# A change to a kernel

A Trainium2 kernel in raw Bass. Each change is traced through the code before it is run; then its result is given, and at the end why.

## The inputs

From the reference program:

~~~python
D_MODEL = 2048
BATCH = 1
SEQ = 256
DEPTH = 1
PLE_DIM = 256
MIX_WIDTH = D_MODEL
HG_KEY = 128
HG_VAL = 128
HG_WIDTH = MIX_WIDTH // 2
HG_HEADS = HG_WIDTH // HG_KEY
ATT_HEAD_DIM = 128
ATT_WIDTH = MIX_WIDTH - HG_WIDTH
ATT_HEADS = ATT_WIDTH // ATT_HEAD_DIM
DILATED_BRANCHES = ((128, 1), (512, 4), (2048, 16))
ATT_BLOCK = 128
CHUNK = 64
D_FF = 5632
CONV_WIDTH = 3
EPS = 1e-6
IN_SIZES = (HG_WIDTH, HG_WIDTH, HG_WIDTH, HG_WIDTH, ATT_WIDTH, ATT_WIDTH, ATT_WIDTH)
IN_COLS = sum(IN_SIZES)
Q_BLOCK = 128
MIX_WIDTH_2 = D_MODEL
DIFF_HEADS = 4
DIFF_QK_DIM = 128
DIFF_V_DIM = 2 * DIFF_QK_DIM
DIFF_WIDTH = DIFF_HEADS * DIFF_V_DIM
GMLP_CHUNK = 128
GMLP_GROUPS = 8
GMLP_GROUP_DIM = 128
GMLP_WIDTH = GMLP_GROUPS * GMLP_GROUP_DIM
IN_DIM = 3 * DIFF_HEADS * 2 * DIFF_QK_DIM // 2 * 2 // 2 * 1 + 0
IN_DIM = 2 * (DIFF_HEADS * 2 * DIFF_QK_DIM) + DIFF_WIDTH + 2 * GMLP_WIDTH
NUM_BUCKETS = 32
MAX_DISTANCE = 128
FFN_HIDDEN = ((8 * D_MODEL // 3 + 255) // 256) * 256
def setup_inputs(seed=0):
    out = dict(first_inputs(seed))
    for name, value in second_inputs(seed + 1).items():
        if name != "x":
            out[name + "_2"] = value
    return out
def setup_inputs(seed=0):
    import zlib
    import numpy as np
    out = dict(_drawn_inputs(seed))
    spreads = {}
    factors = {'conv_b': 2.922,
     'ffn_norm_g_2': 2.906,
     'lambda_q1_2': 5.532,
     'lambda_k2_2': 64.0,
     'subln_g_2': 3.622,
     'gmlp_ln_g_2': 5.632,
     'gmlp_ln_b_2': 23.254,
     'gmlp_b_2': 4.703}
    for name, (base, spread) in spreads.items():
        noise = np.random.default_rng([zlib.crc32(name.encode()), seed]).standard_normal(out[name].shape)
        drawn = base * np.exp(spread * noise) if base else spread * noise
        out[name] = __import__('jax').numpy.asarray(drawn.astype(out[name].dtype))
    for name, factor in factors.items():
        out[name] = (out[name] * factor).astype(out[name].dtype)
    return out
~~~

## The kernel

This version passes the check below. Parts that the changes do not touch are left out, as marked.

~~~python
import itertools
from contextlib import ExitStack
import concourse.bass as bass
import numpy as np
from concourse import mybir
ALU = mybir.AluOpType
ACT = mybir.ActivationFunctionType
AX = mybir.AxisListType
F32 = mybir.dt.float32
F32R = mybir.dt.float32r
U32 = mybir.dt.uint32
P = 128
# ... lines 13 to 31 left out
HALVES = {"out1": 10, "down1": 36, "down1b": 38, "pg1": 40, "out2": 54, "down2": 80, "down2b": 80, "pg2": 80}
# ... lines 33 to 35 left out
H_AFTER = {"out1": "up", "down1": "pg1", "pg1": "in2", "out2": "glu", "down2": "pg2", "pg2": "out"}
# ... lines 37 to 41 left out
SEVEN = {"down2": (3, 5, 7, 9, 11, 13, 15, 17), "down2b": (3, 5, 7, 9, 11, 13, 15, 17)}
SEVEN_BEFORE = {"down2": 0, "down2b": 8}
# ... lines 44 to 51 left out
PHASES = [("in1", 7, 8, 4), ("out1", 2, 8, 4), ("pe1", 1, 2, 1), ("up", 11, 8, 4), ("down1", 1, 22, 11),
          ("down1b", 1, 22, 11), ("pe2", 1, 2, 1), ("pg1", 2, 8, 4), ("in2", 5, 8, 4), ("out2", 2, 8, 4),
          ("glu", 11, 8, 4), ("down2", 1, 22, 11), ("down2b", 1, 22, 11), ("pg2", 2, 8, 4)]
OUT_PIECES = [(0, 0, 1024), (0, 1024, 1024), (1, 0, 512), (1, 512, 512), (1, 1024, 512)]
FIRST_HALVES = 5
RAW = 4
# ... lines 58 to 74 left out
def stream_plan():
    plan, chunk, group, used = {}, 0, 0, [0] * RAW
    last = [None] * RAW
    for name, iters, body, per in PHASES:
        uses = [len(range(s, body, RAW)) for s in range(RAW)]
        back = [[RAW] * body for _ in range(2)]
        for i in range(iters):
            for j in range(body):
                c = chunk + i * body + j
# ... lines 84 to 86 left out
        plan[name] = dict(iters=iters, body=body, per=per, chunk=chunk, group=group,
                          used=list(used), uses=uses, back=back)
        chunk += iters * body
        group += 2 * IN1_ROWS if name == "in1" else 0
        used = [u + iters * n for u, n in zip(used, uses)]
    return plan
def two_blocks_program(nc: bass.Bass, t: dict, out: bass.AP):
    plan = stream_plan()
    ctx = ExitStack()
    with ctx:
# ... lines 97 to 99 left out
        def sem(name):
            if name not in sems:
                sems[name] = ctx.enter_context(nc.semaphore(name))
            return sems[name]
# ... lines 104 to 146 left out
        at = 0
# ... lines 148 to 210 left out
        sums_high = {"down2": xa_r[:, 0:1536], "down2b": ff_r[:, 0:1536]}
        form_slots = {"down2": [xw(1536 + 1024 * n, 1024) for n in range(2)], "down2b": [ffw(1536 + 1024 * n, 1024) for n in range(2)]}
        form_factors = {"down2": [xa_r[:, 1536 + 1024 * n:1536 + 1024 * (n + 1)] for n in range(2)],
                        "down2b": [ff_r[:, 1536 + 1024 * n:1536 + 1024 * (n + 1)] for n in range(2)]}
        first_product = {"down2": xw(3584, 512), "down2b": ffw(3584, 512)}
        product_sums = {ph: [form_slots[ph][0][:, 0:512], form_slots[ph][0][:, 512:1024]] for ph in SEVEN}
# ... lines 217 to 267 left out
        def chunk_no(ph, i, j):
            return plan[ph]["chunk"] + i * plan[ph]["body"] + j
        def seven_no(ph, c):
            return SEVEN_BEFORE[ph] + SEVEN[ph].index(c)
        def tile_step(first):
            return FORM_STEP if 4 * FORM_TILES[0] <= first < 4 * FORM_TILES[-1] else 1
        def landed_count(ph, j):
            return (plan[ph]["used"][j % RAW] + j // RAW + 1) * 16
        def iterations(eng, ph, body, peel=0, unroll=False, tail=0):
            n = plan[ph]["iters"]
# ... lines 278 to 294 left out
        def _(sp):
            def weight(w, k0, nk, c0, n, step=1):
                return w.rearrange("(k p) n -> p k n", p=P)[:, k0:k0 + step * (nk - 1) + 1:step, bass.ds(c0, n)]
            def load(ph, i, j, src, peeled=True):
                pl = plan[ph]
                s = j % RAW
                c = chunk_no(ph, i, j)
# ... lines 302 to 307 left out
            def columns(ph, mats, width, kts=KT, at=None, order=None, peel=0, column=None, after=None):
                def body(i):
                    for j in range(plan[ph]["body"]):
# ... lines 311 to 378 left out
                    at={1: both(put_queries(0), put_queries(2)), 2: both(take_queries(0), take_queries(2)),
                        5: both(put_queries(1), put_queries(3)), 6: both(take_queries(1), take_queries(3))},
                    column=lambda i: 1024 * IN1_ORDER[i], after=lambda i: store_bias() if i == 0 else None)
            def load_row(name, src):
                sp.dma_start(gain_row[name], src.broadcast_to([P, D])).then_inc(sem("gain_row_landed"), 16)
            def load_down_row(i):
                sp.wait_ge(sem("up_low"), plan["up"]["iters"])
                load_row("down1", t["ln_ffn_post"])
            def load_final_row(i):
                if i == 0:
                    sp.wait_ge(sem("chunks_multiplied"), plan["pg2"]["chunk"])
                    load_row("out", t["final_norm_g_2"].rearrange("(o d) -> o d", o=1))
            def put_p(n):
                sp.wait_ge(sem("p_turned"), n)
                sp.dma_start(p_dram, p_turned[n - 1]).then_inc(sem("p_landed"), 16)
            def take_p(n):
                sp.wait_ge(sem("p_landed"), 96 * n - 64)
                for j in range(4):
                    column = bass.AP(p_dram.tensor, p_dram.offset + P * j, [[512, 32], [32 * 512, 4], [1, P]])
                    sp.dma_start(block_rows(p_in[n - 1], j), column).then_inc(sem("p_landed"), 16)
            def load_p(n, src):
                sp.dma_start(p_in[n - 1].rearrange("p (a d) -> p a d", a=2), src).then_inc(sem("p_landed"), 16)
            def load_second_p(i):
                sp.wait_ge(sem("up_product"), plan["up"]["iters"])
                sp.wait_ge(sem("p_landed"), 96)
                load_p(2, t["p_2"][0, 0].rearrange("(a p) d -> p a d", p=P))
            def put_away(ph):
                no = int(ph[-1])
                sp.wait_ge(sem("pe_read"), 4 * no)
                sp.dma_start(embeds_dram[no - 1], pe_out[ph]).then_inc(sem("pe_stored"), 16)
            def spread_bias(i):
                sp.wait_ge(sem("bias_stored"), 16)
                rows = bias_dram[:, 0:S + P - 1].rearrange("h (o c) -> h o c", o=1).broadcast_to([4, P, S + P - 1])
                sp.dma_start(skewed_dram[:, :, 0:S + P - 1], rows).then_inc(sem("bias_stored"), 16)
            def take_back(ph):
                no = int(ph[-1])
                sp.wait_ge(sem("pe_stored"), 16 * no)
                sp.dma_start(pe_back[ph], embeds_dram[no - 1]).then_inc(sem("pe_loaded"), 16)
            def take_first(i):
                sp.wait_ge(sem("chunks_multiplied"), plan["down1"]["chunk"])
                take_back("pe1")
            def take_second():
                sp.wait_ge(sem("h_ready"), H_READY["pg2"] + 4)
                sp.wait_ge(sem("chunks_multiplied"), plan["pg2"]["chunk"])
                take_back("pe2")
            def put_blocks(n):
                sp.wait_ge(sem("blocks_turned"), n + BEFORE_GLU)
                sp.dma_start(turned_dram, block_turned).then_inc(sem("blocks_stored"), 16)
            def take_blocks(n):
                sp.wait_ge(sem("blocks_stored"), n * 16 + 16 * BEFORE_GLU)
                for j in range(4):
                    sp.dma_start(block_rows(staged, j), block_column(turned_dram, j)).then_inc(sem("blocks_loaded"), 16)
            def put_up_blocks(i, gr):
                sp.wait_ge(sem("blocks_turned"), i * 2 + (gr + 1 + IN1_TURNS))
                sp.dma_start(up_turned_dram, up_block_turned).then_inc(sem("blocks_stored"), 16)
            def take_up_blocks(i, gr):
                sp.wait_ge(sem("blocks_stored"), i * 32 + (16 * gr + 16 + 16 * IN1_TURNS))
                for j in range(4):
                    sp.dma_start(block_rows(up_staged, j), block_column(up_turned_dram, j)).then_inc(sem("blocks_loaded"), 16)
            def paired(ph, w, c0, at):
                for j in range(plan[ph]["body"]):
# ... lines 440 to 446 stand in the diff
                sp.wait_ge(sem("forms_low"), e)
                sp.dma_start(forms_dram[:, first:first + 1024] if isinstance(e, int) else forms_dram[:, bass.ds(first, 1024)],
                             forms[:, :].bitcast(F32)).then_inc(sem("forms_stored"), 16)
# ... lines 450 to 456 stand in the diff
                    sp.wait_ge(sem("turned"), TURNED["up"] + 4)
                    sp.wait_ge(sem("rows_squared"), ROWS_SQUARED["up"] + 4)
                    for n in range(3):
                        sp.dma_start(h_dram[n], h_parts[n]).then_inc(sem(f"h_put{min(n, 1)}"), 16)
                else:
                    take_up_blocks(i - 1, 1)
            def take_h(i):
                sp.wait_ge(sem("up_summed1"), plan["up"]["iters"])
                for n in range(3):
                    sp.dma_start(h_parts[n], h_dram[n]).then_inc(sem("h_back"), 16)
            def earlier(f):
                return lambda i: None if isinstance(i, int) and i == 0 else f(i)
            def h_block_dram(ph, q):
                return turned_dram if (ph, q) in (("pg1", 3), ("pg2", 3)) else up_turned_dram
            def put_h_blocks(ph, q):
                n = h_block_no(ph, q)
                sp.wait_ge(sem("blocks_turned"), n + 1)
                sp.wait_ge(sem("blocks_loaded"), 64 * (n - ((ph, q) in (("pg1", 3), ("pg2", 3)))))
                sp.dma_start(h_block_dram(ph, q), h_turned[ph][q]).then_inc(sem("blocks_stored"), 16)
            def take_h_blocks(ph, q):
                sp.wait_ge(sem("blocks_stored"), 16 * (h_block_no(ph, q) + 1))
                if ph == "pg1":
                    sp.wait_ge(sem("blocks_loaded"), 64 * h_block_no(ph, q))
                elif (ph, q) == ("pg2", 3):
                    pass
                elif q and ph != "glu":
                    sp.wait_ge(sem("factor_ready"), FACTOR[ph] + q)
                elif q >= 2:
                    sp.wait_ge(sem("factor_ready"), FACTOR[ph] + q - 1)
                for j in range(4):
                    sp.dma_start(block_rows(h_staged[ph][q], j), block_column(h_block_dram(ph, q), j)) \
                        .then_inc(sem("last_blocks_loaded" if (ph, q) == ("pg2", 3) else "blocks_loaded"), 16)
            def at_step(n, f):
                return lambda i: f() if isinstance(i, int) and i == n else None
            sp.wait_ge(sem("attended"), 1)
            load_p(1, t["p"][0, 0].rearrange("(a p) d -> p a d", p=P))
            load_row("out1", t["ln_mix_post"])
            columns("out1", [(t["w_out"][0], 0), (t["w_out"][0], 512)], 1024, order=OUT_ORDER,
                    at={7: lambda i: put_p(1) if i == 0 else None, 0: lambda i: take_p(1) if i == 1 else None})
            embedding("pe1", t["w_pe"][0])
            columns("up", [(t["w_up"][0], 0), (t["w_up"][0], FF)], 512, peel=2,
                    at={1: earlier(lambda i: put_up_blocks(i - 1, 0)), 2: earlier(lambda i: take_up_blocks(i - 1, 0)),
                        5: earlier(lambda i: put_up_blocks(i - 1, 1)), 6: put_h},
                    after=lambda i: put_away("pe1") if isinstance(i, int) and i == 0 else None)
            w = t["w_down"][0]
            columns("down1", [(w, 0), (w, 512)], 1024, kts=FT,
                    at={1: lambda i: put_up_blocks(plan["up"]["iters"] - 1, 0), 2: lambda i: take_up_blocks(plan["up"]["iters"] - 1, 0),
                        5: lambda i: put_up_blocks(plan["up"]["iters"] - 1, 1), 6: lambda i: take_up_blocks(plan["up"]["iters"] - 1, 1),
                        9: take_h, 11: load_second_p, 13: load_down_row, 14: take_first,
                        19: lambda i: put_p(2), 20: lambda i: take_p(2)})
            columns("down1b", [(w, 1024), (w, 1536)], 1024, kts=FT, at={6: spread_bias})
            embedding("pe2", t["pl_w_up_2"][0])
            columns("pg1", [(t["w_pg"][0], 0), (t["w_pg"][0], 512)], 1024,
                    peel=1,
                    at={4: at_step(0, lambda: put_h_blocks("pg1", 2)),
                        5: lambda i: put_h_blocks("in2", 0) if i else (take_h_blocks("pg1", 2), put_h_blocks("pg1", 3)),
                        6: lambda i: take_h_blocks("in2", 0) if i else take_h_blocks("pg1", 3),
                        7: lambda i: put_h_blocks("in2", 1) if i else put_away("pe2")})
            sp.wait_ge(sem("pe_stored"), 32)
            sp.wait_ge(sem("bias_stored"), 32)
            for hd in range(4):
# ... lines 518 to 521 left out
                .then_inc(sem("bs_landed"), 16)
            sp.wait_ge(sem("mixed_squared"), 16)
            for n, name in enumerate(["gmlp_ln_g_2", "gmlp_ln_b_2"]):
                sp.dma_start(ln_rows[n], t[name].broadcast_to([P, 1024])).then_inc(sem("ln_rows_landed"), 16)
            def put_ws(i):
                if i == 1:
                    sp.wait_ge(sem("ws_turned"), 1)
                    sp.wait_ge(sem("blocks_loaded"), 64 * (h_block_no("in2", 3) + 1))
                    sp.dma_start(up_turned_dram, ws_turned).then_inc(sem("bias_stored"), 16)
            def take_ws(i):
                if i == 1:
                    sp.wait_ge(sem("bias_stored"), 48)
                    for j in range(4):
                        sp.dma_start(block_rows(ws_staged, j), block_column(up_turned_dram, j)).then_inc(sem("bias_landed"), 16)
            def put_maps(n):
                def put(i):
                    if i == 1 + n // 2:
                        sp.wait_ge(sem("blocks_turned"), BEFORE_MAPS + n + 1)
                        sp.wait_ge(sem("blocks_loaded"), 64 * (BEFORE_MAPS + n))
                        sp.dma_start(turned_dram, map_turned).then_inc(sem("blocks_stored"), 16)
                return put
            def take_maps(n):
                def take(i):
                    if i == 1 + n // 2:
                        sp.wait_ge(sem("blocks_stored"), 16 * (BEFORE_MAPS + n + 1))
                        for j in range(4):
                            sp.dma_start(block_rows(map_blocks[n], j), block_column(turned_dram, j)).then_inc(sem("blocks_loaded"), 16)
                return take
            columns("in2", [(t["w_in_2"][0], 0), (t["w_in_2"][0], 512)], 1024, peel=5,
                    at={0: at_step(0, lambda: take_h_blocks("in2", 1)), 1: put_maps(2), 2: both(take_maps(2), put_ws),
                        3: both(at_step(0, lambda: put_h_blocks("in2", 2)), take_ws),
                        4: both(at_step(0, lambda: take_h_blocks("in2", 2)), put_maps(0)),
                        5: both(take_maps(0), put_maps(3)),
                        6: lambda i: (at_step(0, lambda: put_h_blocks("in2", 3))(i), put_maps(1)(i), take_maps(3)(i)),
                        7: both(at_step(0, lambda: take_h_blocks("in2", 3)), take_maps(1))},
                    column=lambda i: 1024 * IN2_ORDER[i])
            def put_units(gr):
                n = BEFORE_UNITS + gr
                sp.wait_ge(sem("blocks_turned"), n + 1)
                sp.wait_ge(sem("blocks_loaded"), 64 * n)
                sp.dma_start(turned_dram, map_turned).then_inc(sem("blocks_stored"), 16)
            def take_units(gr):
                sp.wait_ge(sem("blocks_stored"), 16 * (BEFORE_UNITS + gr + 1))
                for j in range(4):
                    sp.dma_start(block_rows(unit_blocks[gr], j), block_column(turned_dram, j)).then_inc(sem("blocks_loaded"), 16)
            columns("out2", [(t["w_out_2"][0], 0), (t["w_out_2"][0], 512)], 1024, peel=2,
                    at={1: at_step(0, lambda: put_units(0)), 2: at_step(0, lambda: take_units(0)),
                        4: at_step(1, lambda: put_h_blocks("glu", 0)),
                        5: lambda i: put_units(1) if i == 0 else take_h_blocks("glu", 0),
                        6: lambda i: take_units(1) if i == 0 else put_h_blocks("glu", 1),
                        7: at_step(1, lambda: take_h_blocks("glu", 1))})
            def glu_fifth(i):
                if isinstance(i, int) and i == 0:
                    take_h_blocks("glu", 2)
                elif not isinstance(i, int) or i >= 3:
                    put_forms(i - 2)
            columns("glu", [(t["ffn_w1_2"][0], 0), (t["ffn_w3_2"][0], 0)], 512, peel=3,
                    at={4: at_step(0, lambda: put_h_blocks("glu", 2)), 5: glu_fifth,
                        6: lambda i: put_h_blocks("glu", 3) if isinstance(i, int) and i == 0 else put_blocks(i),
                        7: lambda i: take_h_blocks("glu", 3) if isinstance(i, int) and i == 0 else take_blocks(i)})
            w = t["ffn_w2_2"][0]
# ... lines 583 to 589 stand in the diff
                        6: at_step(0, lambda: take_h_blocks("pg2", 3)), 7: load_final_row})
            for no, (a, c0, n) in enumerate(OUT_PIECES):
                sp.wait_ge(sem("out_rows_too"), no + 1)
                sp.dma_start(out[0, a * P:(a + 1) * P, c0:c0 + n], final_rows[:, a, c0:c0 + n]).then_inc(sem("out_stored"), 16)
            sp.wait_ge(sem("out_stored"), 16 * (len(OUT_PIECES) + 1))
        ATT_SCALE = float(P) ** -0.5
        def bank(n, k=1):
            return ps[:, n:n + k, :].rearrange("p b c -> p (b c)")
        def sum_at(name, a, n):
            return tok[:, NORMS[name] + 4 * a + n:NORMS[name] + 4 * a + n + 1]
        def halves(gr):
            return ps[:, 4 * gr:4 * gr + 4, :]
        def block_half(ap, m, u):
            return ap.rearrange("p n (b u m) -> p n b u m", u=2, m=m)[:, :, :, u, :]
        def of_half(ap, a):
            return ap.rearrange("p (n a t) -> p n a t", a=2, t=P)[:, :, a, :]
        def level_half(l, a):
            return e_ring[l % 2][:, 1024 * a:1024 * (a + 1)].rearrange("p (n t) -> p n t", t=P)
        def later_queries(l, n):
            m = 64 >> (l - 1)
            first = e_ring[l % 2][:, n * P + m:(n + 1) * P]
            return bass.AP(first.tensor, first.offset, [list(first.ap[0]), [1024 - m, 2], [2 * m, 64 // m], [1, m]])
        def x_bank(q):
            return 4 + 2 * (q % 2)
        @block.gpsimd
        def _(pool):
            n_pool = [0]
            def then(ins):
                n_pool[0] += 1
                ins.then_inc(sem("pool_order"), 1)
                pool.wait_ge(sem("pool_order"), n_pool[0])
            then(pool.memset(ident[:, :], 0.0))
            pool.affine_select(out=ident[:, :], in_=ident[:, :], compare_op=ALU.not_equal, fill=1.0,
                               base=0, pattern=[[-1, P]], channel_multiplier=1).then_inc(sem("ident_ready"), 1)
            then(pool.memset(mirror, 0.0))
            pool.affine_select(out=mirror, in_=mirror, compare_op=ALU.not_equal, fill=1.0,
                               base=1 - P, pattern=[[1, P]], channel_multiplier=1).then_inc(sem("ident_ready"), 1)
            pool.memset(ones[:, :], 1.0).then_inc(sem("const_ready"), 1)
            pool.memset(eps[:, :], EPS).then_inc(sem("const_ready"), 1)
            pool.wait_ge(sem("rb_landed"), 16)
            for b, a, e in bucket_runs():
                last = pool.tensor_copy(bias_row[0:4, a:e], rb_in[0:4, b:b + 1].broadcast_to([4, e - a]))
            last.then_inc(sem("bias_row_ready"), 1)
            for l in range(7):
                m = 64 >> l
                for a in range(2):
                    half = level_mask[:, l, a, :].rearrange("p (b m) -> p b m", m=m)
                    then(pool.memset(half, 1.0))
                    then(pool.affine_select(out=half, in_=half, compare_op=ALU.is_ge, fill=0.0, base=-m * a,
                                            pattern=[[-2 * m, 64 // m], [0, m]], channel_multiplier=1))
                    then(pool.affine_select(out=half, in_=half, compare_op=ALU.is_ge, fill=0.0, base=m * a + m - 1,
                                            pattern=[[2 * m, 64 // m], [0, m]], channel_multiplier=-1))
            then(pool.memset(reset, 1.0))
            then(pool.memset(reset.rearrange("p (c t) -> p c t", t=CHUNK)[:, :, 0:1], 0.0))
            pool.wait_ge(sem("modulo_ready"), 2)
            then(pool.memset(count, 1.0))
            then(pool.affine_select(out=count[:, 0:P], in_=count[:, 0:P], compare_op=ALU.is_ge, fill=0.0,
                                    base=1 - P, pattern=[[1, P]], channel_multiplier=1))
            for b in range(3):
                then(pool.tensor_tensor(count[:, b * P:(b + 1) * P], count[:, b * P:(b + 1) * P],
                                        modulo if b else mirrored_modulo, ALU.add))
# ... lines 651 to 677 left out
            def glu_lows(i):
# ... lines 679 to 685 left out
                last.then_inc(sem("glu_low"), 1)
# ... lines 687 to 695 left out
        def _(act):
            A = nc.scalar.activation
            def high(ph, i, j):
                pl = plan[ph]
# ... lines 700 to 702 left out
                c = chunk_no(ph, i, j)
                act.wait_ge(sem(f"raw_landed{s}"), (i * pl["uses"][s] + (pl["used"][s] + j // RAW + 1)) * 16)
                if c >= SPLIT if isinstance(c, int) else True:
                    act.wait_ge(sem("chunks_multiplied"), c - SPLIT + 1)
                seven = ph in SEVEN and i == 0 and j in SEVEN[ph]
# ... lines 708 to 713 left out
            def high_halves(ph, i, j):
                pl = plan[ph]
                c = chunk_no(ph, i, j)
                act.wait_ge(sem(f"raw_landed{j % RAW}"), (i * pl["uses"][j % RAW] + (pl["used"][j % RAW] + j // RAW + 1)) * 16)
                if c >= SPLIT:
                    act.wait_ge(sem("chunks_multiplied"), c - SPLIT + 1)
# ... lines 720 to 728 left out
            def mixed_square(name, n, gr, chunks, half):
# ... lines 730 to 735 left out
                act.wait_ge(sem("chunks_multiplied"), chunks)
# ... lines 737 to 770 left out
            def stream(ph, at=None, peel=0, unroll=False, tail=0, started=False, late=False):
                at = at or {}
                last = ph == NPH[-1]
                final = (plan[ph]["iters"] - 1, plan[ph]["body"] - 1)
                def body(i):
                    for j in range(plan[ph]["body"]):
                        if not (last and i == plan[ph]["iters"] - 1 and j + SPLIT >= plan[ph]["body"]) \
# ... lines 778 to 847 left out
            def rows(no, dst, gr, f):
                act.wait_ge(sem("chunks_multiplied"), 8 * IN1_ROWS + 4 * no + 4)
# ... lines 850 to 860 left out
            def query_evacuation(no):
                act.wait_ge(sem("chunks_multiplied"), 8 * IN1_ROWS + 4 * no + 4)
# ... lines 863 to 931 left out
            def done(ph, i, j):
                return chunk_no(ph, i, j) + 1
# ... lines 934 to 938 left out
            def embed_group(ph, n):
# ... lines 940 to 942 left out
                else:
                    act.wait_ge(sem("chunks_multiplied"), chunk_no(ph, 0, n // 2) + 1)
# ... lines 945 to 970 left out
            def up_evacuation(i, gr):
                act.wait_ge(sem("chunks_multiplied"), done("up", i, 4 * gr + 3))
# ... lines 973 to 1001 left out
            def silu_gate(i):
                act.wait_ge(sem("chunks_multiplied"), done("glu", i, 6 if in_turn("glu", i) else 3))
# ... lines 1004 to 1041 left out
            ups = plan["up"]["iters"]
# ... lines 1043 to 1065 left out
            def sigmoid(ph, n):
                act.wait_ge(sem("chunks_multiplied"), done(ph, n // 2, 6 + n if in_turn(ph, n // 2) else 4 * (n % 2) + 3))
# ... lines 1068 to 1081 left out
            def map_evacuation(n):
                act.wait_ge(sem("chunks_multiplied"), done("in2", n // 2, 6 + n if n < 2 else 4 * (n % 2) + 3))
# ... lines 1084 to 1089 left out
            def unit_gelu(gr):
                act.wait_ge(sem("chunks_multiplied"), done("in2", 4, 4 * gr + 3))
# ... lines 1092 to 1102 left out
            def gate_gelu(gr):
                act.wait_ge(sem("chunks_multiplied"), done("in2", 2, 4 * gr + 3))
# ... lines 1105 to 1109 left out
            def diff_values(gr):
                act.wait_ge(sem("chunks_multiplied"), done("in2", 3, 4 * gr + 3))
# ... lines 1112 to 1170 left out
                0: steps({0: lambda: factor_high(0), 1: lambda: row_squares("glu", 1)}),
                2: steps({1: lambda: staged_high("glu", 0)}),
                3: steps({0: lambda: factor_high(1)}),
                4: steps({1: lambda: staged_high("glu", 1)}),
                7: steps({0: lambda: row_squares("glu", 0), 1: lambda: row_squares("glu", 2)})})
# ... lines 1176 to 1179 left out
            glus = plan["glu"]["iters"]
            def copy_first_product(ph):
                act.wait_ge(sem("chunks_multiplied"), chunk_no(ph, 0, SEVEN[ph][-1]) + 1)
                A(first_product[ph], bank(4), ACT.Copy).then_inc(sem("first_product"), 1)
            stream("down2", unroll=True, at={
                2: lambda i: glu_high(glus - 1),
                SEVEN["down2"][-1]: lambda i: copy_first_product("down2")})
            stream("down2b", unroll=True, at={
                4: lambda i: staged_high("pg2", 0),
                12: lambda i: staged_high("pg2", 1),
                SEVEN["down2b"][-1]: lambda i: copy_first_product("down2b")})
# ... lines 1191 to 1195 left out
                1: steps({0: lambda: staged_high("pg2", 2)}),
                3: steps({0: last_staged_high, 1: lambda: sigmoid("pg2", 2)}),
                4: steps({1: lambda: row_squares("out", 2)}),
                6: steps({0: lambda: sigmoid("pg2", 0)}),
                7: steps({0: lambda: (sigmoid("pg2", 1), row_squares("out", 0))})})
            act.wait_ge(sem("h_ready"), H_READY["out"] + 2)
            def last_sigmoid(a):
                A(sigmoids["pg2"][1][:, 512 * a:512 * (a + 1)], bank(2 + a), ACT.Sigmoid).then_inc(sem("last_sigmoid"), 1)
# ... lines 1204 to 1217 left out
            act.wait_ge(sem("chunks_multiplied"), done("pg2", 1, 7))
# ... lines 1219 to 1226 left out
        def _(pe):
# ... lines 1228 to 1264 left out
            def group_free(ph, i, gr):
# ... lines 1266 to 1282 left out
                elif ph == "down1":
                    pe.wait_ge(sem("up_rows"), plan["up"]["iters"] * 2 + (gr - 1))
                elif ph == "glu" and isinstance(i, int) and i == 0:
                    pe.wait_ge(sem("h_ready"), H_READY["glu"] + 3 + gr)
                elif ph in ("glu", "down2"):
                    n = plan["glu"]["iters"] if ph == "down2" else i
# ... lines 1289 to 1291 left out
                elif ph == "down2b":
# ... lines 1293 to 1307 left out
            def last_chunks(x, gr, i, j0):
# ... lines 1309 to 1317 left out
                pe.wait_ge(sem("w_lo_ready"), chunk_no(NPH[-1], i, j0 + 1) + 1)
                part_of(j0 + 1, 0, 2, 2).then_inc(sem("half_multiplied"), 1)
                part_of(j0, 1, 0, 4).then_inc(sem("chunks_multiplied"), 1)
                part_of(j0 + 1, 1, 0, 4).then_inc(sem("chunks_multiplied"), 1)
            def stream(ph, x, ready=None, order=None, at=None, middle=None, tail=0, peel=0, unroll=False, inside=None):
                pl = plan[ph]
                per = pl["per"]
                name, base = ready
                def body(i):
                    for j in range(pl["body"]):
# ... lines 1328 to 1339 left out
                        else:
                            pe.wait_ge(sem("w_lo_ready"), chunk_no(ph, i, j) + 1)
# ... lines 1342 to 1346 left out
                        if opening:
# ... lines 1348 to 1358 left out
                            last.then_inc(sem("chunks_multiplied"), 1)
                            continue
                        if ph == NPH[-1] and i == pl["iters"] - 1 and j >= pl["body"] - 2:
# ... lines 1362 to 1384 left out
                        last.then_inc(sem("chunks_multiplied"), 1)
# ... lines 1386 to 1390 left out
            def eight_products(ph, j, hi, lo):
# ... lines 1392 to 1394 left out
                for a in range(2):
                    for n, k in enumerate(range(first, first + 4 * tile_step(first), tile_step(first))):
                        x, c = g[:, k, :], slice(n * 512, (n + 1) * 512)
                        last = three(2 * gr + a, x[:, a * P:(a + 1) * P], x[:, S + a * P:S + (a + 1) * P], hi[:, c], lo[:, c],
                                     first == 0 and n == 0, j == plan[ph]["body"] - 1 and n == 3)
                return last
            def seven_products(ph, j, hi, lo):
                no, n = seven_no(ph, j), SEVEN[ph].index(j)
                begin, end = n == 0, j == SEVEN[ph][-1]
# ... lines 1404 to 1419 left out
            def landed_forms(ph, n):
                before = len(range(n % 2, len(SEVEN["down2"]), 2)) if ph == "down2b" else 0
                return 16 * (before + n // 2 + 1)
            def paired(ph, name):
                for j in range(plan[ph]["body"]):
                    pe.wait_ge(sem(name), (j // 2 if j in SEVEN[ph] else (EIGHT[j][1] + 3 * tile_step(EIGHT[j][1])) // 4) + 1)
                    pe.wait_ge(sem("w_lo_ready"), chunk_no(ph, 0, j) + 1)
                    products = seven_products if j in SEVEN[ph] else eight_products
                    products(ph, j, w_hi[j % SPLIT][:, :], w_lo[j % SPLIT][:, :]).then_inc(sem("chunks_multiplied"), 1)
            def embedding(ph, after, turned):
                no = int(ph[-1])
                pe.wait_ge(sem("p_ready"), no)
                for j in range(2):
                    pe.wait_ge(sem("w_lo_ready"), chunk_no(ph, 0, j) + 1)
# ... lines 1434 to 1448 left out
                    last.then_inc(sem("chunks_multiplied"), 1)
# ... lines 1450 to 1645 left out
            paired("down2", "glu_low")
            paired("down2b", "glu_low")
            stream("pg2", xa, ("factor_ready", FACTOR["pg2"]), unroll=True)
        @block.vector
        def _(dve):
# ... lines 1651 to 1656 left out
            def low(ph, i, j):
                pl = plan[ph]
                if j >= pl["body"]:
                    i, j = i + 1, j - pl["body"]
                dve.wait_ge(sem("w_hi_ready"), chunk_no(ph, i, j) + 1)
                V.tensor_tensor(w_lo[j % SPLIT][:, :], raw[j % RAW][:, :], w_hi[j % SPLIT][:, :].bitcast(F32),
                                ALU.subtract).then_inc(sem("w_lo_ready"), 1)
            def low_halves(ph, i, j, no):
# ... lines 1665 to 1668 left out
                dve.wait_ge(sem("w_hi_ready"), chunk_no(ph, i, j) + 1)
# ... lines 1670 to 1757 left out
            def stream(ph, evac=None, peel=0, at=None, unroll=False, tail=0, started=False, before=None, early=False):
                pl = plan[ph]
# ... lines 1760 to 1762 left out
                def skipped(i, j):
                    late = {"out1": 1, "down1b": 1}.get(ph, 0)
                    return isinstance(i, int) and (i == pl["iters"] - 1 and j >= pl["body"] - late
# ... lines 1766 to 1768 left out
                def body(i):
                    for j in range(pl["body"]):
# ... lines 1771 to 1773 left out
                        if early and q == per - 1:
                            dve.wait_ge(sem("chunks_multiplied"), chunk_no(ph, i, j) + 1)
                            evac(i, gr)
                        if not (last and i == pl["iters"] - 1 and j + SPLIT >= pl["body"]):
                            if last and (i, j + SPLIT) == (pl["iters"] - 1, pl["body"] - 1):
# ... lines 1779 to 1783 left out
                        if evac and not early and q == per - 1 and not (last and (i, j) == (pl["iters"] - 1, pl["body"] - 1)):
                            dve.wait_ge(sem("chunks_multiplied"), chunk_no(ph, i, j) + 1)
# ... lines 1786 to 1891 left out
            def late_queries():
                dve.wait_ge(sem("chunks_multiplied"), 16)
# ... lines 1894 to 2131 left out
            ups = plan["up"]["iters"]
# ... lines 2133 to 2273 left out
                   at={0: steps({0: lambda: factor_low(0)}), 2: steps({0: lambda: factor_product(1), 1: lambda: staged_low("glu", 0)}),
                       3: steps({0: lambda: factor_low(1)}), 4: steps({1: lambda: staged_low("glu", 1)}),
                       6: lambda i: turn_h("glu", 2 * i), 7: lambda i: turn_h("glu", 2 * i + 1)})
            def glu_product(i, gr):
                if gr == 0:
                    return
                dve.wait_ge(sem("glu_gate_ready"), i + 1)
                dve.wait_ge(sem("blocks_turned"), i + BEFORE_GLU)
                for a in range(2):
                    last = V.scalar_tensor_tensor(glu_rows[:, a, :], bank(2 + a), tok[:, NORMS["glu"] + 12 + a:NORMS["glu"] + 13 + a],
                                                  glu_gate[:, a, :], ALU.mult, ALU.mult)
                last.then_inc(sem("glu_product"), 1)
                dve.wait_ge(sem("glu_product"), i + 1)
                if not (isinstance(i, int) and i == 0):
                    dve.wait_ge(sem("glu_low"), i)
                dve.wait_ge(sem("blocks_stored"), i * 16 + 16 * BEFORE_GLU)
                for a in range(2):
                    last = V.transpose(block_columns(block_turned, a), glu_rows[:, a, :].rearrange("p (k j c) -> p k j c", k=4, c=32))
                last.then_inc(sem("blocks_turned"), 1)
            stream("glu", glu_product, peel=1,
                   at={0: first(lambda: row_sums("glu")), 1: first(lambda: (norm_scale("glu"), staged_low("glu", 2))),
                       3: first(lambda: staged_low("glu", 3))})
            def early_sums(ph, c):
                no = seven_no(ph, c)
                dve.wait_ge(sem(f"raw_landed{c % RAW}"), landed_count(ph, c))
                n = SEVEN[ph].index(c)
                dve.wait_ge(sem("chunks_multiplied"), chunk_no(ph, 0, c - 4) + 1 if n >= 2 else plan[ph]["chunk"])
                blocks = raw[c % RAW][:, :].rearrange("p (k b n) -> p b k n", k=2, b=2)
                V.tensor_tensor(sums[no % 2][:, 0:1024].rearrange("p (k n) -> p k n", k=2), blocks[:, 1],
                                raw[c % RAW][:, 0:1024].rearrange("p (k n) -> p k n", k=2), ALU.subtract).then_inc(sem("sums"), 1)
            def late_sums(ph, c):
                no, r, t_ = seven_no(ph, c), raw[c % RAW], sums[seven_no(ph, c) % 2]
                dve.wait_ge(sem("sums"), 3 * no + 1)
                V.tensor_tensor(r[:, 512:1024], r[:, 1536:2048], t_[:, 0:512], ALU.subtract).then_inc(sem("sums"), 1)
                dve.wait_ge(sem("sums"), 3 * no + 2)
                V.tensor_tensor(t_[:, 1024:1536], r[:, 1024:1536], r[:, 512:1024], ALU.subtract).then_inc(sem("sums"), 1)
            def low_sums(ph, c):
                no = seven_no(ph, c)
                dve.wait_ge(sem("sums_high"), no + 1)
                V.tensor_tensor(sums_low[no % 2], sums[no % 2], sums_high[ph].bitcast(F32), ALU.subtract).then_inc(sem("sums_low"), 1)
            def block_of(n, a):
                return h_rows[:, a, 512 * n:512 * (n + 1)]
            def merge_products(ph, n):
                dve.wait_ge(sem("first_product"), 1 + n // 2)
                u, u3 = product_sums[ph]
                V.tensor_tensor(block_of(n, 0), block_of(n, 0), first_product[ph], ALU.add)
                then(V.tensor_tensor(u, first_product[ph], bank(6), ALU.add))
                V.tensor_tensor(u3, u, bank(7), ALU.add)
                then(V.tensor_tensor(u, u, bank(5), ALU.add))
            def add_group(n, gr):
                hq = row_quad(h_rows, n + gr)
                V.tensor_tensor(hq, hq, halves_of(bank(2 * gr, 2)), ALU.add).then_inc(sem("h_ready"), 1)
            def first_group(ph, n):
                then(V.tensor_tensor(block_of(n, 1), block_of(n, 1), product_sums[ph][1], ALU.add))
                add_group(n, 0)
            def second_group(ph, n):
                u, u3 = product_sums[ph]
                V.tensor_tensor(block_of(n + 1, 0), block_of(n + 1, 0), u, ALU.add)
                V.tensor_tensor(u3, u3, bank(5), ALU.add).then_inc(sem("products_read"), 1)
                dve.wait_ge(sem("products_read"), 1 + n // 2)
                then(V.tensor_tensor(block_of(n + 1, 1), block_of(n + 1, 1), u3, ALU.add))
            def paired(ph, n, at):
                done_at = SEVEN[ph][-1]
                for j in range(plan[ph]["body"]):
# ... lines 2338 to 2348 stand in the diff
                        early_sums(ph, j + 4)
                    if j == done_at:
                        merge_products(ph, n)
                    if j == done_at + 1:
                        first_group(ph, n)
                    if j in at:
                        at[j]()
                    if j == done_at + 2:
                        second_group(ph, n)
            paired("down2", 0, {19: lambda: turn_h("pg2", 0), 21: lambda: early_sums("down2b", SEVEN["down2b"][0])})
            paired("down2b", 2, {4: lambda: staged_low("pg2", 0), 6: lambda: turn_h("pg2", 1), 12: lambda: staged_low("pg2", 1),
                                 19: lambda: turn_h("pg2", 2), 21: lambda: turn_h("pg2", 3)})
            def final_gain(n):
                dve.wait_ge(sem("h_ready"), H_READY["out"] + n + 1)
                if n == 0:
                    dve.wait_ge(sem("gain_row_landed"), 16 * GAIN_ROW_NO["out"])
                gain = gain_row["out"][:, 512 * n:512 * (n + 1)].rearrange("p (o c) -> p o c", o=1).broadcast_to([P, 2, 512])
                return V.tensor_tensor(row_quad(final_rows, n), row_quad(h_rows, n), gain, ALU.mult)
            stream("pg2", lambda i, gr: gate("pg2", 2 * i + gr) if (i, gr) != (1, 1) else None,
                   at={0: steps({1: lambda: final_gain(0)}), 1: steps({0: lambda: staged_low("pg2", 2)}), 2: steps({1: lambda: final_gain(1)}),
                       3: steps({0: lambda: staged_low("pg2", 3)}), 6: steps({1: lambda: final_gain(2)})}, unroll=True)
            at = NORMS["out"]
            for a in range(2):
                dve.wait_ge(sem("last_sigmoid"), a + 1)
                g3 = sigmoids["pg2"][1][:, 512 * a:512 * (a + 1)]
                then(V.tensor_tensor(g3, g3, pe_rows["pe2"][3][:, 512 * a:512 * (a + 1)], ALU.mult))
                hq = row_quad(h_rows, 3)[:, a, :]
                V.tensor_tensor(hq, hq, g3, ALU.add).then_inc(sem("last_added"), 1)
                dve.wait_ge(sem("last_added"), a + 1)
                V.tensor_tensor(row_quad(final_rows, 3)[:, a, :], hq, gain_row["out"][:, 1536:2048], ALU.mult)\
                    .then_inc(sem("final_gained"), 1)
                dve.wait_ge(sem("rows_squared"), ROWS_SQUARED["out"] + 3)
                dve.wait_ge(sem("last_squared"), a + 1)
                V.tensor_reduce(tok[:, at + 8 + a:at + 9 + a], tok[:, at + 4 * a:at + 4 * a + 4], AX.X, ALU.add)\
                    .then_inc(sem("tokens_summed"), 1)
                dve.wait_ge(sem("tokens_rooted"), NORM_NO["out"] + a)
                dve.wait_ge(sem("final_gained"), a + 1)
                V.reciprocal(tok[:, at + 12 + a:at + 13 + a], tok[:, at + 10 + a:at + 11 + a]).then_inc(sem("out_scale_ready"), 1)
                dve.wait_ge(sem("out_scale_ready"), a + 1)
                for half, c0, n in OUT_PIECES:
                    if half == a:
                        o = final_rows[:, a, c0:c0 + n]
                        V.tensor_scalar(o, o, tok[:, at + 12 + a:at + 13 + a], None, ALU.mult).then_inc(sem("out_rows_too"), 1)
_INS = ["x", "p", "ln_mix_pre", "w_in", "lb_logits", "hgrn_norm", "w_out", "ln_mix_post", "ln_ffn_pre", "w_up", "conv_w",
        "conv_b", "w_down", "ln_ffn_post", "w_pe", "w_pg", "p_2", "w_in_2", "w_out_2", "attn_norm_g_2", "ffn_norm_g_2",
        "final_norm_g_2", "lambda_q1_2", "lambda_k1_2", "lambda_q2_2", "lambda_k2_2", "subln_g_2", "rel_bias_2",
        "gmlp_ln_g_2", "gmlp_ln_b_2", "gmlp_ws_2", "gmlp_b_2", "ffn_w1_2", "ffn_w3_2", "ffn_w2_2", "pl_w_up_2",
        "pl_w_gate_2"]
def kernel(**inputs):
    import numpy as _np
    import concourse.bacc as _bacc
    from concourse import mybir as _mybir
    from concourse.bass_utils import run_bass_kernel_spmd as _run
    nc = _bacc.Bacc("TRN2", target_bir_lowering=False, num_devices=1, dynamic_dma_scratch_size=1024)
    arrays, args = {}, {}
    for name in _INS:
        a = _np.ascontiguousarray(inputs[name])
        arrays[f"in_{name}_dram"] = a
        args[name] = nc.dram_tensor(f"in_{name}_dram", a.shape, _mybir.dt.from_np(a.dtype), kind="ExternalInput").ap()
    out = nc.dram_tensor("out_0_dram", (1, S, D), _mybir.dt.float32, kind="ExternalOutput").ap()
    two_blocks_program(nc, args, out)
    r = _run(nc, [arrays], core_ids=[0])
    return r.results[0]["out_0_dram"]
~~~

## The check

Each version is built for the chip and then run in the instruction-level simulator with its race detector on. The run must end, and the outputs must be finite and agree with the reference within bounds. A version can fail by a data race, a semaphore race, a deadlock, NaN or inf, wrong values, a read of memory that it has not written, or a refusal by the build. The simulator fills memory that was never written with NaN and refuses most reads of bytes that still belong to an earlier tile. The race detector takes semaphore waits and drains, with what follows from them, as order. Queue order serves between TensorE's matmuls and transposes, except in the row-tile case below; on another engine it does not order a compute instruction's write after an earlier compute instruction's read, whatever the distance. It also counts as data races, when nothing orders them, two engines on one PSUM bank and 32-partition quadrant, reads included; two matmuls from different row tiles of one tiling mode into one bank and quadrant; and two Pool instructions in which different Q7 cores both read or both write the same 16 partitions, the cores being counted from each operand's start partition. A wait on an engine's compute instruction covers its earlier compute instructions. Most reads of SBUF or PSUM bytes last written under another tensor's name are refused, padding included.

## Change 1, to the kernel above

~~~diff
--- before.py
+++ after.py
@@ -440,7 +440,7 @@
                     if j in at:
                         at[j]()
                     load(ph, 0, j, weight(w, 2 * j - 1, 2, c0, 1024, FORM_STEP) if j in SEVEN[ph] else weight(w, EIGHT[j][1], 4, c0 + 512 * EIGHT[j][0], 512, tile_step(EIGHT[j][1])))
-                    if j - 2 in SEVEN[ph]:
+                    if j - 2 in SEVEN[ph] and (ph == "down2" or j >= SEVEN[ph][2]):
                         take_forms(ph, j - 2)
             def put_forms(e):
                 first = (e - 1) * 1024
@@ -450,7 +450,9 @@
             def take_forms(ph, c):
                 n, first = SEVEN[ph].index(c), (c // 2 - 1) * 1024
                 sp.wait_ge(sem("forms_stored"), 16 * (c // 2))
-                sp.wait_ge(sem("chunks_multiplied"), chunk_no(ph, 0, c - 4) + 1 if n >= 2 else plan[ph]["chunk"])
+                sp.wait_ge(sem("chunks_multiplied"), chunk_no(ph, 0, c - 4) + 1 if n >= 2 else plan["down2"]["chunk"])
+                if ph == "down2b" and n < 2:
+                    sp.wait_ge(sem("glu_low"), plan["glu"]["iters"])
                 sp.dma_start(form_factors[ph][n % 2].bitcast(F32), forms_dram[:, first:first + 1024]).then_inc(sem(f"forms_landed{n % 2}"), 16)
             def put_h(i):
                 if isinstance(i, int) and i == 0:
@@ -583,7 +585,8 @@
             paired("down2", w, 0,
                    at={6: lambda: put_blocks(plan["glu"]["iters"]), 7: lambda: take_blocks(plan["glu"]["iters"])})
             paired("down2b", w, 1024,
-                   at={4: lambda: (put_h_blocks("pg2", 0), take_h_blocks("pg2", 0)), 13: lambda: (put_h_blocks("pg2", 1), take_h_blocks("pg2", 1))})
+                   at={0: lambda: (take_forms("down2b", SEVEN["down2b"][0]), take_forms("down2b", SEVEN["down2b"][1])),
+                       4: lambda: (put_h_blocks("pg2", 0), take_h_blocks("pg2", 0)), 13: lambda: (put_h_blocks("pg2", 1), take_h_blocks("pg2", 1))})
             columns("pg2", [(t["pl_w_gate_2"][0], 0), (t["pl_w_gate_2"][0], 512)], 1024, peel=2,
                     at={2: at_step(1, take_second), 4: at_step(0, lambda: (put_h_blocks("pg2", 2), take_h_blocks("pg2", 2))),
                         5: at_step(0, lambda: put_h_blocks("pg2", 3)),
@@ -2338,11 +2341,11 @@
                     if j == plan[ph]["body"] - 1:
                         dve.wait_ge(sem("chunks_multiplied"), chunk_no(ph, 0, plan[ph]["body"]))
                         add_group(n, 1)
-                    if j == 0 and ph == "down2":
-                        early_sums(ph, 3)
                     low(ph, 0, j + SPLIT)
                     if j + SPLIT in SEVEN[ph]:
                         low_sums(ph, j + SPLIT)
+                    if j == 0 and ph == "down2":
+                        early_sums(ph, 3)
                     if j + 3 in SEVEN[ph]:
                         late_sums(ph, j + 3)
                     if j + 4 in SEVEN[ph] and j:
~~~

### Trace

1. The hunks, in order.
 - SP `paired`: the guard on `take_forms(ph, j - 2)` gains `ph == "down2" or j >= SEVEN[ph][2]`.
 - SP `take_forms`: for n < 2 the `chunks_multiplied` wait becomes `plan["down2"]["chunk"]`, and down2b adds a wait on `glu_low`. Buffers: `form_factors["down2b"]` in `ff_r`. Semaphores: `forms_landed0` and `forms_landed1`.
 - SP down2b `at`: step 0 takes forms 3 and 5.
 - DVE `paired`: at j = 0 of down2, `early_sums(3)` moves behind `low(ph, 0, SPLIT)`. It touches `sums` and `raw[3]`.

2. Guard, by hand. `SEVEN["down2b"]` is (3, 5, 7, ..., 17), so `SEVEN[ph][2]` is 7. The call is made at j = c + 2.
 - j = 5: c = 3, 5 >= 7 is false, skipped.
 - j = 7: c = 5, 7 >= 7 is true, taken.
 - j = 9: c = 7, taken. j = 19: c = 17, taken.
 Form 5 is therefore taken at step 0 and again at j = 7. The down2b phase issues nine transfers for eight forms.

3. Counts on `forms_landed1`. In down2, n = 1, 3, 5, 7 bring it to 64. In down2b the first take of n = 1 gives 80 and the duplicate gives 96. `landed_forms("down2b", 3)` is 16 * (4 + 1 + 1) = 96, so the duplicate can meet the wait meant for c = 9. The wait for n = 1 is 80, which increments from either transfer can help meet. The later waits all run one transfer behind.

4. Does anything order the duplicate against the first take or against PE's reading of form 5? At j = 7, n is 1, so its waits are `forms_stored` >= 32, `chunks_multiplied` >= `plan["down2"]["chunk"]` and `glu_low`. All three were met at step 0. The raw-slot wait inside `load` is left out. Reuse of slot 7 % 4 = 3 needs chunk 3 consumed from `raw`, not chunk 5 multiplied. In the printed lines the duplicate writes `form_factors["down2b"][1]` unordered with PE's reads for chunk 5, and possibly with the first write.

5. The take at step 0, n = 1, against the last take of down2. Down2 c = 17 has n = 7 on `forms_landed1`. It is issued at j = 19 after `chunks_multiplied` reaches chunk 13 + 1. PE waits for `landed_forms("down2", 7)` = 16 * (0 + 3 + 1) = 64. SP then issues loads 20 and 21 and enters down2b, where `at[0]` comes before the load. The old wait for n < 2 was `plan["down2b"]["chunk"]`, meaning all 22 chunks of down2 multiplied, so PE had already seen 64. The new wait is met before down2 begins.

6. Can the loads close that gap? Load 21 reuses slot 1, which held chunk 17. Its readers are ACT's split and DVE's `low` and sums. `high` waits for chunk 17 - SPLIT multiplied. SPLIT's value is not printed, but it is at least 1, so this reaches chunk 16 at most. None of these printed paths waits on `forms_landed1` at 64. The lines of `load` itself are left out. The Trainium skill's page on DMA states that completion is not FIFO per issuing engine, and that two DMAs in flight on one semaphore let the later one's early increments fill the earlier one's count. So the wait for 64 can be met by the n = 1 transfer of down2b while n = 7 is still landing.

7. `forms_landed0` in the same place. Down2 n = 6 is c = 15, whose wait is also 64. If SPLIT is 2, load 21 implies chunk 15 multiplied and this semaphore closes. That does not help n = 7.

8. The `glu_low` wait: can SP block itself? The last `put_blocks` and `take_blocks` are at steps 6 and 7 of down2, ahead of it in SP's order. `forms_stored` needs 16 and 32, from `put_forms` during glu. No cycle. Other users of `ff_r` are left out, so the early write there cannot be judged further.

9. DVE swap. `low` for chunk SPLIT waits for `w_hi_ready`, which needs chunk 0 multiplied. Chunk 0 is an eight-product chunk and needs no sums. `early_sums(3)` still precedes `late_sums(3)`, whose wait `sums` >= 1 remains right. No deadlock and no changed count.

10. Ranking. Two faults share a root in the lost order. The first met is at the end of down2: `forms_landed1` is raised by down2b's form 5 with PE's wait for down2's form 17 possibly still open. The second, certain from the tuple, is the duplicate take at j = 7, which mixes increments on the same semaphore again and also makes a data race on the factor buffer. The forecast is a semaphore race, with a data race as the alternative report.

Verdict before the run: it fails with a semaphore race (chance of passing: 3 in 100).

### Result

The version failed with a semaphore race.

~~~text
SemaphoreRace: SP (I-1072) increments semaphore 146:forms_landed1 from 64 to 80 and is not ordered after PE (I-10228)'s wait for it >= 64, which can be met by SP (I-1060) (incremented it to 64) and also by this update: on hardware the wait may pass after either.
~~~

## Trying a fix

Steps 5 and 6 found it: `forms_landed1` goes 64 to 80 by SP's early form 5 while PE's wait for 64, down2's chunk 17, is open. SP needs chunk 17 multiplied first. Steps 2 to 4 found the duplicate; the guard must test `j - 2`.

~~~diff
--- before.py
+++ after.py
@@ -441,5 +441,5 @@
                         at[j]()
                     load(ph, 0, j, weight(w, 2 * j - 1, 2, c0, 1024, FORM_STEP) if j in SEVEN[ph] else weight(w, EIGHT[j][1], 4, c0 + 512 * EIGHT[j][0], 512, tile_step(EIGHT[j][1])))
-                    if j - 2 in SEVEN[ph] and (ph == "down2" or j >= SEVEN[ph][2]):
+                    if j - 2 in SEVEN[ph] and (ph == "down2" or j - 2 >= SEVEN[ph][2]):
                         take_forms(ph, j - 2)
             def put_forms(e):
@@ -453,4 +453,5 @@
                 sp.wait_ge(sem("chunks_multiplied"), chunk_no(ph, 0, c - 4) + 1 if n >= 2 else plan["down2"]["chunk"])
                 if ph == "down2b" and n < 2:
+                    sp.wait_ge(sem("chunks_multiplied"), chunk_no("down2", 0, SEVEN["down2"][-1]) + 1)
                     sp.wait_ge(sem("glu_low"), plan["glu"]["iters"])
                 sp.dma_start(form_factors[ph][n % 2].bitcast(F32), forms_dram[:, first:first + 1024]).then_inc(sem(f"forms_landed{n % 2}"), 16)
~~~

PE multiplies chunk 17 only after its wait for 64, so both early takes follow their counted waits, on `forms_landed0` too. The guard leaves eight takes, ending each semaphore at 128. Form 17 is taken at step 19, before SP's new wait, so no cycle appears. The remaining risk is an unprinted user of `ff_r` columns 1536 to 3584 during the last chunks of down2, which could show as a data race. A pass is more likely than not. Chance of passing: 77 in 100.

The patched version passed the check.

The pass confirms that the semaphore race is gone and shows no second fault; the patched version was not run on a chip. The patch cures the fault and keeps both takes at step 0. They can still be issued ahead of down2's chunks 18 to 21, which the old wait did not allow. Form 3 waits for chunk 17 where chunk 15 would do, a little more order than it needs. The guard hunk was not run alone.

## Why change 1 failed

For a wait for at least a count, an uncounted increment is safe when ordered after that wait or after the increments that it counted. The race detector's message shows the first missing, and nothing printed supplied the second. `plan["down2b"]["chunk"]` had supplied the first, through all 22 chunks of down2. Without it a chip could multiply with a partly landed form, by the rule of the Trainium skill's DMA page that step 6 cites (not run).

The trace in hindsight. The trace's forecast was right. Steps 5 and 6 decided it, and the result settles step 6's doubt about the left-out lines of `load`: they give no such order.

Step 10 is false in "Two faults share a root in the lost order". The duplicate take comes from the guard `j >= SEVEN[ph][2]`, which tests j where c = j - 2 is meant. Step 2's count holds: 2 + 1 + 6 = 9 takes for eight forms. The patched version lacks the duplicate, since `j - 2 >= SEVEN[ph][2]` starts at c = 7; the duplicate's own failure was not shown by a run.

Step 9 holds: the patched version keeps the swap and passed.

To carry over. When a DMA take is moved ahead into the previous phase's tail, check that its issuer still waits for the consumer to pass its last wait on the shared semaphore, or for the increments which that wait counts. Also run the guard that skips the moved takes with real indices, so that each is issued exactly once.
